# A change to a kernel

A Trainium2 kernel in Tile. Each change is traced through the code before it is run; then its result is given, and at the end why.

## The inputs

From the reference program:

~~~python
D_MODEL = 1024
BATCH = 1
SEQ = 4096
DEPTH = 1
DEC_BATCH = 8
DEC_SEQ = 1
PAST_LEN = 4096
PAGE_SIZE = 128
A_HEADS = 4
A_DK = 128
A_DV = 128
A_WIDTH = A_HEADS * A_DV
A_QKV = 3 * A_WIDTH
CONV_W = 4
CHUNK = 64
B_HEADS = 8
B_KV_HEADS = 2
B_HD = 64
B_GROUP = B_HEADS // B_KV_HEADS
B_WIDTH = B_HEADS * B_HD
B_KV_WIDTH = B_KV_HEADS * B_HD
WINDOW = 128
BLOCK = 128
ROPE_THETA = 10000.0
MIX_WIDTH = A_WIDTH + B_WIDTH
DEEPNORM_ALPHA = (2 * DEPTH) ** 0.25
DEEPNORM_BETA = (8 * DEPTH) ** -0.25
LN_EPS = 1e-5
RMS_EPS = 1e-6
L2_EPS = 1e-6
OFF_A_QKV = 0
OFF_A_Z = OFF_A_QKV + A_QKV
OFF_A_BETA = OFF_A_Z + A_WIDTH
OFF_A_DECAY = OFF_A_BETA + A_HEADS
OFF_B_Q = OFF_A_DECAY + A_HEADS
OFF_B_K = OFF_B_Q + B_WIDTH
OFF_B_V = OFF_B_K + B_KV_WIDTH
OFF_B_Z = OFF_B_V + B_KV_WIDTH
PROJ_COLS = OFF_B_Z + B_WIDTH
kernel_name = "hymba_gdn_swa_sink_decode_step"
~~~

The reference program's inputs, by name, type and shape:

~~~text
x_prompt: float32 [1, 4096, 1024]
x_sample: float32 [8, 1, 1024]
state_conv: float32 [1, 8, 3, 1536]
state_delta: float32 [1, 8, 4, 128, 128]
cache_swa_k: float32 [1, 8, 128, 2, 64]
cache_swa_v: float32 [1, 8, 128, 2, 64]
c_prompt: float32 [1, 1024]
c_sample: float32 [8, 1024]
w_ada: float32 [1, 1024, 3072]
b_ada: float32 [1, 3072]
w_in: float32 [1, 1024, 3336]
conv_w: float32 [1, 4, 1536]
a_log: float32 [1, 4]
dt_bias: float32 [1, 4]
norm_a: float32 [1, 128]
sinks: float32 [1, 8]
w_out: float32 [1, 1024, 1024]
ln_g: float32 [1, 1024]
ln_b: float32 [1, 1024]
~~~

## The kernel

This version passes the check below. Parts that the changes do not touch are left out, as marked.

~~~python
import numpy as np
import concourse.bass as bass
import concourse.tile as tile
import concourse.bacc as bacc
from concourse import mybir
from concourse.bass_utils import run_bass_kernel_spmd
from contextlib import ExitStack
F32 = mybir.dt.float32
F16 = mybir.dt.float16
BF16 = mybir.dt.bfloat16
AF = mybir.ActivationFunctionType
ALU = mybir.AluOpType
PSUM = bass.MemoryType.PSUM
DRAM = bass.MemoryType.DRAM
D = 1024
NB = 8
OFF_AZ = 1536
OFF_BD = 2048
OFF_BQ = 2056
OFF_BK = 2568
OFF_BZ = 2824
WS = 64.0
IWS = 1.0 / WS
ALPHA = 2.0 ** 0.25
# ... lines 25 to 27 left out
OUTS = ["y_prompt", "y_sample", "conv_p", "delta_p", "swa_k_p", "swa_v_p",
        "conv_s", "delta_s", "swa_k_s", "swa_v_s"]
def body(ctx, tc, I, O, seq):
    nc = tc.nc
    NS = seq // 256
    NT = seq // 128
    pe, act, dve, pool, sp = nc.tensor, nc.scalar, nc.vector, nc.gpsimd, nc.sync
    def mm(out, l, r, st=True, sp_=True):
        pe.matmul(out, l, r, start=st, stop=sp_)
    cst = ctx.enter_context(tc.tile_pool(name="cst", bufs=1))
    dr = ctx.enter_context(tc.tile_pool(name="dr", bufs=1, space=DRAM))
    cf = cst.tile([128, 704], F32, name="cf")
    act.dma_start(cf, I["cf"])
    ident = cf[:, 0:128]
    ones = cf[:, 256:384]
    lv0 = cf[:, 384:640]
    c16 = cst.tile([128, 256], F16, name="c16")
    pool.dma_start(c16, I["c16"])
    id16 = c16[:, 0:128]
    triU = c16[:, 128:256]
    cb = cst.tile([128, 256], BF16, name="cb")
    dve.tensor_copy(cb[:, 0:128], ident)
    dve.tensor_copy(cb[:, 128:256], cf[:, 128:256])
    idb = cb[:, 0:128]
    negm = cb[:, 128:256]
    half_neg = cf[:, 640:672]
    half_pos = cf[:, 672:704]
    smc = cst.tile([128, 20], F32, name="smc")
    pool.dma_start(smc[:, 0:4], I["a_log"][0:1, :].to_broadcast([128, 4]))
    pool.dma_start(smc[:, 4:8], I["dt_bias"][0:1, :].to_broadcast([128, 4]))
    pool.dma_start(smc[:, 8:16], I["sinks"][0:1, :].to_broadcast([128, 8]))
    nega = cst.tile([128, 4], F32, name="nega")
    act.activation(nega, smc[:, 0:4], AF.Exp)
# ... lines 61 to 63 left out
    shiftT = cst.tile([128, 8, 9], F32, name="shiftT")
    scaleT = cst.tile([128, 8, 9], F32, name="scaleT")
    gateT = cst.tile([128, 8, 9], F32, name="gateT")
    cols = cst.tile([128, 128], F32, name="cols")
    cw64 = cst.tile([128, 12], F32, name="cw64")
    hsT = cst.tile([128, 8, 16], F16, name="hsT")
    fS = cst.tile([128, NT, 4], F32, name="fS")
    msT = cst.tile([128, 8, 8], F32, name="msT")
    def cwj(j, blk):
        return cols[:, 24 + 12 * j + blk:25 + 12 * j + blk]
    normc = cols[:, 72:73]
    hD = dr.tile([NS, 128, 4096], F16, name="hD")
    oD = dr.tile([NT, 128, 512], F32, name="oD")
    wD = dr.tile([6, 2, 128, 1024], F16, name="wD")
    wS = dr.tile([2, 8, 128, 3584], F16, name="wS")
    bD = dr.tile([NT, 128, 512], F32, name="bD")
    D1 = [dr.tile([32, 1024], F32, name=f"D1_{i}") for i in range(2)]
    D2 = [dr.tile([32, 1024], F32, name=f"D2_{i}") for i in range(2)]
    wv = I["w_in"][0].rearrange("(k p) c -> p k c", p=128)
    av = I["w_ada"][0].rearrange("(k p) c -> p k c", p=128)
    def softplus_ops(t, x, out, shape, nm):
        ab = t.tile(shape, F32, name=nm + "ab", bufs=2)
        dve.scalar_tensor_tensor(ab, x, -1.0, x, op0=ALU.mult, op1=ALU.max)
        u = t.tile(shape, F32, name=nm + "u", bufs=2)
        act.activation(u, ab, AF.Exp, scale=-1.0)
        p = t.tile(shape, F32, name=nm + "p", bufs=2)
        dve.tensor_scalar(p, u, LOG1P[-1], None, op0=ALU.mult)
        for c in LOG1P[-2::-1]:
            dve.scalar_tensor_tensor(p, p, c, u, op0=ALU.add, op1=ALU.mult)
        dve.scalar_tensor_tensor(out, x, 0.0, p, op0=ALU.max, op1=ALU.add)
    hpx = ctx.enter_context(ExitStack())
    hp = hpx.enter_context(tc.tile_pool(name="hp", bufs=2))
    with ExitStack() as p1:
        w1a = p1.enter_context(tc.tile_pool(name="w1a", bufs=1))
        w1b = p1.enter_context(tc.tile_pool(name="w1b", bufs=1))
        wf = p1.enter_context(tc.tile_pool(name="wf", bufs=2))
        w1p = p1.enter_context(tc.tile_pool(name="w1p", bufs=1))
        stg = p1.enter_context(tc.tile_pool(name="stg", bufs=2))
        wk = p1.enter_context(tc.tile_pool(name="wk", bufs=2))
        sml = p1.enter_context(tc.tile_pool(name="sml", bufs=2))
        pga = p1.enter_context(tc.tile_pool(name="pga", bufs=1, space=PSUM))
        pxt = p1.enter_context(tc.tile_pool(name="pxt", bufs=1, space=PSUM))
        pst = p1.enter_context(tc.tile_pool(name="pst", bufs=1, space=PSUM))
        pj = p1.enter_context(tc.tile_pool(name="pj", bufs=2, space=PSUM))
        pgi = p1.enter_context(tc.tile_pool(name="pgi", bufs=3, space=PSUM))
        def tr_ps(shape, dt=F32):
            return pst.tile(shape, dt, name="tr")
        def xt_ps(shape, dt=F32):
            return pxt.tile(shape, dt, name="xt")
        def load_x(s):
            xs = []
            for a in range(2):
                x = wf.tile([128, D], F32, name="x", bufs=2)
                sp.dma_start(x, I["x_prompt"][0, s * 256 + a * 128:s * 256 + (a + 1) * 128, :])
                xs.append(x)
            return xs
        def xt_tr(xs, pools, kps=range(4)):
            out = []
            for kp, p in zip(kps, pools):
                ps = p.tile([128, 2, 256], F32, name={id(pxt): "xt", id(pj): "pj"}.get(id(p), "tr"))
                for kk in range(2):
                    k = 2 * kp + kk
                    for a in range(2):
                        pe.transpose(ps[:, kk, a * 128:(a + 1) * 128], xs[a][:, k * 128:(k + 1) * 128], ident)
                out.append(ps)
            return out
        nbig = [0]
        def big():
            nbig[0] += 1
            return wk.tile([128, 1024], F32, name=("Aqk", "Kd", "Vn")[nbig[0] % 3], bufs=2)
        def ada(i):
            st = big()
            sp.dma_start(st, I["w_ada"][0, i // 2 * 128:i // 2 * 128 + 128, i % 2 * 1024:i % 2 * 1024 + 1024])
            return st
        adas = [ada(i) for i in range(6)]
        rows = wf.tile([128, 128], F32, name="dec", bufs=2)
# ... lines 140 to 143 left out
        crow = wf.tile([9, D], F32, name="th", bufs=1)
        act.dma_start(crow[0:1, :], I["c_prompt"])
        act.dma_start(crow[1:9, :], I["c_sample"])
        xs_rows = wk.tile([8, D], F32, name="U", bufs=1)
        sp.dma_start(xs_rows, I["x_sample"].rearrange("b o d -> (b o) d"))
        xs = load_x(0)
        ps = tr_ps([128, 8, 9])
        for k in range(8):
            pe.transpose(ps[:, k, :], crow[:, k * 128:(k + 1) * 128], ident[0:9, 0:9])
        cT = w1p.tile([128, 8, 9], F32, name="cT")
        dve.tensor_copy(cT, ps)
        cT16 = w1p.tile([128, 2, 8, 9], F16, name="cT16")
        dve.tensor_copy(cT16[:, 0], cT)
        dve.tensor_sub(cT16[:, 1], cT, cT16[:, 0])
        ps = tr_ps([128, 128])
        pe.transpose(ps, rows, ident)
        dve.tensor_copy(cols, ps)
        dve.tensor_scalar(cw64, cols[:, 60:72], IWS, None, op0=ALU.mult)
        def gate_cols():
            part, dst, one = 2, gateT, 1.0
            for blk in range(8):
                cc = part * 8 + blk
                ps = xt_ps([128, 9])
                for hf in range(2):
                    st = stg.tile([128, 4, 256], F32, name="stg")[:, 0:2].rearrange("p a (b c) -> p (a b) c", c=128)
                    sp.dma_start(st, av[:, 4 * hf:4 * hf + 4, cc * 128:(cc + 1) * 128])
                    for k in range(4):
                        mm(ps, st[:, k, :], cT[:, 4 * hf + k, :], hf + k == 0, hf + k == 4)
                dve.tensor_scalar(dst[:, blk, :], ps, cols[:, cc:cc + 1], one, op0=ALU.add, op1=ALU.add)
                yield
        def split(dst_h, dst_l, src):
            act.activation(dst_h, src, AF.Copy, scale=WS)
            dve.scalar_tensor_tensor(dst_l, src, WS, dst_h, op0=ALU.mult, op1=ALU.subtract)
        rps = [pgi.tile([9, 512], F32, name="pgi") for _ in range(3)] + [pga.tile([9, 512], F32, name="pga")]
        xp = xt_tr(xs, (pj, pj, pxt, pst))
        for k in range(8):
            w16 = wk.tile([128, 2, 2, 1024], F16, name="kqv", bufs=2)
            for z in range(2):
                st = adas[2 * k + z] if 2 * k + z < 6 else ada(2 * k + z)
                split(w16[:, z, 0], w16[:, z, 1], st)
                for ci, wi in ((0, 0), (1, 0), (0, 1)):
                    for q in range(2):
                        mm(rps[2 * z + q], cT16[:, ci, k, :], w16[:, z, wi, q * 512:(q + 1) * 512],
                           k == 0 and ci + wi == 0, k == 7 and wi == 1)
        arow = wk.tile([9, 2048], F32, name="kqv", bufs=2)
        for q in range(4):
            if q % 2 == 0:
                act.activation(arow[:, q * 512:(q + 1) * 512], rps[q], AF.Copy, scale=IWS)
            else:
                dve.tensor_scalar(arow[:, q * 512:(q + 1) * 512], rps[q], IWS, None, op0=ALU.mult)
        ps = pgi.tile([128, 16, 9], F32, name="pgi")
        for b in range(16):
            pe.transpose(ps[:, b, :], arow[:, b * 128:(b + 1) * 128], ident[0:9, 0:9])
# ... lines 197 to 199 left out
        ps = pgi.tile([128, 8, 8], F32, name="pgi")
        for k in range(8):
            pe.transpose(ps[:, k, :], xs_rows[:, k * 128:(k + 1) * 128], ident[0:8, 0:8])
        hs32 = wk.tile([128, 8, 8], F32, name="ut", bufs=1)
        dve.tensor_mul(hs32, ps, scaleT[:, :, 1:9])
# ... lines 205 to 208 left out
        def load_w1(g):
            t = (w1a if g < 8 else w1b).tile([128, 2, 8, 128], F16, name=f"w1_{g}")
            st = big().rearrange("p (k c) -> p k c", k=8)
            sp.dma_start(st, wv[:, :, g * 128:(g + 1) * 128])
            split(t[:, 0], t[:, 1], st)
            w1[g] = t
        wbd = w1p.tile([128, 8, 16], F16, name="wbd")
        wbd32 = wk.tile([128, 8, 8], F32, name="r", bufs=1)
        def load_bd():
            sp.dma_start(wbd32, wv[:, :, OFF_BD:OFF_BD + 8])
            split(wbd[:, :, 0:8], wbd[:, :, 8:16], wbd32)
        hist = w1p.tile([128, 12, 3], F32, name="hist")
        dve.memset(hist, 0.0)
        S = w1p.tile([128, 4, 128], F32, name="S")
        dve.memset(S, 0.0)
        VTd = [w1p.tile([128, 8, 128], F32, name=f"VTd{i}") for i in range(1)]
        XE = [w1p.tile([128, 2, 4, 128], F16, name=f"XE{i}") for i in range(1)]
        XZ = [w1p.tile([128, 2, 4, 128], F16, name=f"XZ{i}") for i in range(1)]
        V64 = [w1p.tile([128, 2, 4, 64], F16, name=f"V64{i}") for i in range(1)]
        VR = [w1p.tile([128, 2, 4, 64], F16, name=f"VR{i}") for i in range(1)]
        for t in VTd + XE + XZ + V64 + VR:
            pool.memset(t, 0.0)
        def xt(s, xs, pre=()):
            hT = hp.tile([128, 2, 8, 256], F16, name="hT", bufs=2)
            for kp in range(4):
                ps = pre[kp] if kp < len(pre) else xt_tr(xs, (pxt,), (kp,))[0]
                h32 = wf.tile([128, 2, 256], F32, name="h32", bufs=2)
                for kk in range(2):
                    k = 2 * kp + kk
                    if pre and kk == 1:
                        dve.tensor_scalar(h32[:, kk], ps[:, kk], scaleT[:, k, 0:1], shiftT[:, k, 0:1],
                                          op0=ALU.mult, op1=ALU.add)
# ... lines 241 to 247 left out
        def front(s, hT, ahead):
# ... lines 249 to 254 left out
            bdS = sml.tile([128, 2, 16], F32, name="bdS")
            act.activation(bdS, bd, AF.Copy, scale=IWS)
            x8 = sml.tile([128, 2, 8], F32, name="x8")
            dve.tensor_add(x8, bdS[:, :, 0:8], bdS[:, :, 8:16])
            be = sml.tile([128, 2, 4], F32, name="be")
            act.activation(be, x8[:, :, 0:4], AF.Tanh, scale=0.5)
            dve.tensor_scalar(be, be, 1.0, 0.5, op0=ALU.add, op1=ALU.mult)
            xd = sml.tile([128, 2, 4], F32, name="xd")
            dve.tensor_add(xd, x8[:, :, 4:8], dtb[:, None, :].to_broadcast([128, 2, 4]))
            g = sml.tile([128, 2, 4], F32, name="g")
# ... lines 265 to 267 left out
            g16 = sml.tile([128, 2, 8], F16, name="g16")
# ... lines 269 to 274 left out
            G = sml.tile([128, 4, 8], F32, name="G")
# ... lines 276 to 278 left out
            eGl = sml.tile([128, 2, 4], F32, name="eGl")
            decs = []
            for c in range(2):
                dec = wf.tile([128, 4, 128], F32, name="dec", bufs=2)
                pg = pga.tile([128, 4, 128], F32, name="pga")
# ... lines 284 to 293 left out
            kqv = wk.tile([128, 8, 256], F32, name="kqv", bufs=2)
            vv = wf.tile([128, 4, 256], F32, name="vv", bufs=1)
            U = wk.tile([128, 8, 128], F32, name="U", bufs=1)
            U16 = wk.tile([128, 2, 8, 128], F16, name="U16", bufs=1)
            Aqk = wk.tile([128, 8, 128], F32, name="Aqk", bufs=2)
            Kd = wk.tile([128, 8, 128], F32, name="Kd", bufs=2)
            Vn = wk.tile([128, 8, 128], F32, name="Vn", bufs=2)
            sse = sml.tile([128, 2, 8], F32, name="sse")
            sc = sml.tile([128, 6, 8], F32, name="sc")
            junk = wf.tile([128, 128], F32, name="junk", bufs=1)
            def group(grp, dst):
                for pr in range(2):
                    b0 = grp * 4 + pr * 2
                    u = wf.tile([128, 2, 259], F32, name="u", bufs=3)
                    pool.tensor_copy(u[:, :, 0:3], hist[:, b0:b0 + 2, :])
                    ps = pj.tile([128, 2, 256], F32, name="pj")
                    for b2 in range(2):
                        n = 0
                        w = w1[b0 + b2]
                        for k in range(8):
                            for wi, hi in ((0, 0), (0, 1), (1, 0)):
                                mm(ps[:, b2, :], w[:, wi, k, :], hT[:, hi, k, :], n == 0, n == 23)
                                n += 1
                    act.activation(u[:, :, 3:259], ps, AF.Copy, scale=IWS)
                    for b2 in range(2):
# ... lines 319 to 321 left out
                        for j in range(3):
                            dve.scalar_tensor_tensor(d, u[:, b2, j:j + 256], cwj(j, blk), d,
                                                     op0=ALU.mult, op1=ALU.add)
                    pool.tensor_copy(hist[:, b0:b0 + 2, :], u[:, :, 256:259])
                th = wf.tile([128, 4, 256], F32, name="th", bufs=1)
                act.activation(th, dst, AF.Tanh, scale=0.5)
                dve.scalar_tensor_tensor(dst, th, 1.0, dst, op0=ALU.add, op1=ALU.mult)
            group(1, kqv[:, 4:8])
            for c in range(2):
                pk = tr_ps([128, 4, 128])
                for h in range(4):
                    pe.transpose(pk[:, h, :], kqv[:, 4 + h, c * 128:(c + 1) * 128], ident)
                for h in range(4):
                    m = 4 * c + h
# ... lines 336 to 338 left out
            dve.tensor_scalar(sc[:, 5], sse[:, 1], 0.25, None, op0=ALU.mult)
            pool.tensor_tensor(sc[:, 0], sc[:, 5], half_pos[:, 0:8], op=ALU.pow)
            dve.reciprocal(sc[:, 1], sse[:, 1])
            dve.tensor_mul(sc[:, 2], be.rearrange("p a b -> p (a b)"), sc[:, 1])
# ... lines 343 to 345 left out
            for c in range(2):
                cs = slice(c * 128, (c + 1) * 128)
                for hp in range(2):
                    pa = pga.tile([128, 2, 2, 128], F32, name="pga")
# ... lines 350 to 378 left out
        def lanes(s, U):
# ... lines 380 to 384 left out
            LU = w1p.tile([128, 32, 32], F32, name="LU", bufs=1)
            for cg in range(4):
                sp.dma_start(LU[32 * cg:32 * cg + 32].rearrange("p a b -> p (a b)"), d1)
            LV = w1p.tile([128, 8, 32], F32, name="LV", bufs=1)
            dve.tensor_copy(LV.rearrange("p a b -> p (a b)"), lv0)
            lt = w1p.tile([128, 8, 32], F32, name="lt", bufs=1)
# ... lines 391 to 404 left out
            vt16 = w1p.tile([128, 2, 8, 2, 32], F16, name="vt16")
# ... lines 406 to 410 left out
        def gdn_inv(c, U16, vt, vt16):
            V = wk.tile([128, 4, 128], F32, name="V", bufs=2)
            Vo = wk.tile([128, 2, 4, 2, 32], F16, name="Vo", bufs=1)
            xe, xz, v64, vr = XE[0], XZ[0], V64[0], VR[0]
            m0 = 4 * c
            def mm3(out, l, r):
                for n, (a, b) in enumerate(P3):
                    mm(out, l(a), r(b), n == 0, n == 2)
            def sub(dst, src):
                act.activation(dst[0], src, AF.Copy)
                dve.tensor_sub(dst[1], src, dst[0])
            pb = pgi.tile([128, 4, 128], F32, name="pgi")
# ... lines 423 to 427 left out
            px = pgi.tile([128, 4, 2, 32], F32, name="pgi")
# ... lines 429 to 431 left out
            pv = pgi.tile([128, 4, 2, 32], F32, name="pgi")
# ... lines 433 to 437 left out
            pt = pgi.tile([128, 4, 128], F32, name="pgi")
# ... lines 439 to 441 left out
            p2 = pgi.tile([128, 4, 64], F32, name="pgi")
# ... lines 443 to 445 left out
            p3 = pgi.tile([128, 4, 64], F32, name="pgi")
# ... lines 447 to 450 left out
        def gdn_c(s, c, kqv, G, sc, Aqk, Kd, Vn, eGl, V):
            cs = slice(c * 128, (c + 1) * 128)
            m0 = 4 * c
            pk = pgi.tile([128, 4, 128], F32, name="pgi")
            for h in range(4):
                mm(pk[:, h, :], kqv[:, 4 + h, cs], S[:, h, :])
            r = wk.tile([128, 4, 128], F32, name="r", bufs=1)
# ... lines 458 to 460 left out
            pq = pgi.tile([128, 4, 128], F32, name="pgi")
            for h in range(4):
                mm(pq[:, h, :], kqv[:, h, cs], S[:, h, :])
            oq = wk.tile([128, 4, 128], F32, name="oq", bufs=2)
            for h in range(4):
                act.activation(oq[:, h, :], pq[:, h, :], AF.Copy, scale=G[:, 0, m0 + h:m0 + h + 1])
            pw = pgi.tile([128, 4, 128], F32, name="pgi")
            for h in range(4):
                mm(pw[:, h, :], V[:, h, :], r[:, h, :])
            ut = wk.tile([128, 4, 128], F32, name="ut", bufs=1)
            dve.tensor_mul(ut, pw, sc[:, 2, m0:m0 + 4][:, :, None].to_broadcast([128, 4, 128]))
            pS = pgi.tile([128, 4, 128], F32, name="pgi")
# ... lines 473 to 477 left out
            po = pgi.tile([128, 4, 128], F32, name="pgi")
# ... lines 479 to 482 left out
            ss = sml.tile([128, 4], F32, name="ss")
# ... lines 484 to 488 left out
        def prep(i):
            i, hf = divmod(i, 2)
            st = stg.tile([128, 4, 256], F32, name="stg")[:, 0:2].rearrange("p a (b c) -> p (a b) c", c=128)
            sp.dma_start(st, wv[:, 4 * hf:4 * hf + 4, OFF_BQ + 128 * i:OFF_BQ + 128 * i + 128])
            t = stg.tile([128, 4, 2, 256], F16, name="wt", bufs=1)
            t2 = t[:, 0:2].rearrange("p a b (c d) -> p a (b c) d", d=128)
            split(t2[:, 0], t2[:, 1], st)
            sp.dma_start(wD[i, hf], t2.rearrange("p a k c -> p (a k c)"))
        def prep_s(i):
            blk, r = divmod(i, 8)
            u, kp = divmod(r, 2)
            b = stg.tile([128, 4, 256], F32, name="stg")
# ... lines 501 to 519 left out
            t = stg.tile([128, 3, 256], F32, name="stt", bufs=1)
            def split_s(w, src):
                act.activation(w[:, :, 0], src, AF.Copy)
                pool.tensor_tensor(w[:, :, 1], src, w[:, :, 0], op=ALU.subtract)
            def diff(o, x, y):
                pool.tensor_tensor(o, x, y, op=ALU.subtract)
# ... lines 526 to 529 left out
            w = stg.tile([128, 4, 2, 256], F16, name="wt", bufs=1)
            split_s(w, b)
            sp.dma_start(wS[blk, r][:, 0:2048], w.rearrange("p a b c -> p (a b c)"))
            w = stg.tile([128, 4, 2, 256], F16, name="wt", bufs=1)
            split_s(w[:, 0:3], t)
            sp.dma_start(wS[blk, r][:, 2048:3584], w[:, 0:3].rearrange("p a b c -> p (a b c)"))
        def dec_a():
# ... lines 537 to 544 left out
            ul = dt_.tile([128, 12, 8], F32, name="ul", bufs=1)
            us = dt_.tile([128, 12, 8], F32, name="us", bufs=1)
# ... lines 547 to 553 left out
            bds = dt_.tile([8, 16], F32, name="bds", bufs=1)
            act.activation(bds, bd, AF.Copy, scale=IWS)
            bdx = dt_.tile([8, 8, 8], F32, name="bdx", bufs=1)
            b8 = dt_.tile([8, 8], F32, name="b8", bufs=1)
# ... lines 558 to 561 left out
            be = dt_.tile([128, 4, 8], F32, name="dbe", bufs=1)
            act.activation(be, rp[:, 0:4, :], AF.Tanh, scale=0.5)
            dve.tensor_scalar(be, be, 1.0, 0.5, op0=ALU.add, op1=ALU.mult)
            xd = dt_.tile([128, 4, 8], F32, name="dxd", bufs=1)
            dve.tensor_add(xd, rp[:, 4:8, :], dtb[:, :, None].to_broadcast([128, 4, 8]))
            g = dt_.tile([128, 4, 8], F32, name="dg", bufs=1)
            softplus_ops(sml, xd, g, [128, 4, 8], "dsp")
            dve.tensor_mul(g, g, nega[:, :, None].to_broadcast([128, 4, 8]))
            eg = dt_.tile([128, 4, 8], F32, name="deg", bufs=1)
            act.activation(eg, g, AF.Exp)
            yield
            crs = [wf.tile([24, 1024], F32, name="x", bufs=2) for _ in range(2)]
# ... lines 574 to 580 left out
            cbuf = dt_.tile([128, 12, 8, 3], F32, name="cbuf", bufs=1)
            act.activation(cbuf.rearrange("p a b j -> p a (b j)"), cps, AF.Copy)
            y = dt_.tile([128, 12, 8], F32, name="dy", bufs=1)
            y2 = dt_.tile([128, 12, 8], F32, name="dy2", bufs=1)
# ... lines 585 to 592 left out
            cns = [wf.tile([8, 1024], F32, name="x", bufs=2) for _ in range(2)]
# ... lines 594 to 601 left out
            sqp = dt_.tile([128, 12, 8], F32, name="dsq", bufs=1)
# ... lines 603 to 605 left out
            rn = dt_.tile([64, 2], F32, name="drn", bufs=1)
# ... lines 607 to 610 left out
            kq = dt_.tile([128, 4, 8, 2], F32, name="dkq", bufs=1)
# ... lines 612 to 614 left out
            prod = dt_.tile([128, 4, 8], F32, name="dprod", bufs=1)
# ... lines 616 to 618 left out
            qk = dt_.tile([128, 4, 8], F32, name="dqk", bufs=1)
            dve.tensor_copy(qk, qkp)
            oT = dt_.tile([128, 4, 8], F32, name="doT", bufs=1)
            yield
            for b in range(8):
                Sb = wk.tile([128, 4, 128], F32, name="Sb", bufs=1)
# ... lines 625 to 628 left out
                t1 = sml.tile([128, 4], F32, name="dt1")
                dl = sml.tile([128, 4], F32, name="ddl")
# ... lines 631 to 646 left out
            osq = dt_.tile([128, 4, 8], F32, name="dosq", bufs=1)
# ... lines 648 to 650 left out
            of = dt_.tile([32, 2], F32, name="dof", bufs=1)
# ... lines 652 to 664 left out
        def ahead(s):
            if s < NS:
                nxt[0] = xt(s, load_x(s))
# ... lines 668 to 687 left out
        hr = w1p.tile([36, 128], F32, name="hr")
# ... lines 689 to 691 left out
    with ExitStack() as p2:
        wzp = p2.enter_context(tc.tile_pool(name="wzp", bufs=1, side="right", **W2))
        wz = wzp.tile([128, 8, 7, 2, 2, 128], F16, name="wz")
        lnp = p2.enter_context(tc.tile_pool(name="lnp", bufs=1, side="right", **W2))
        gateB = lnp.tile([128, D], F32, name="gateB")
        lng = lnp.tile([128, D], F32, name="lng")
        lnb = lnp.tile([128, D], F32, name="lnb")
        zt = lnp.tile([128, 8, 8], F32, name="ezt")
        p2a = p2.enter_context(ExitStack())
        w2a = p2a.enter_context(tc.tile_pool(name="w2a", bufs=1, **W2))
        wa = p2a.enter_context(tc.tile_pool(name="wa", bufs=2, **W2))
        wk = p2a.enter_context(tc.tile_pool(name="wk2", bufs=2, **W2))
        sml = p2a.enter_context(tc.tile_pool(name="sml2", bufs=2, **W2))
        pst = p2.enter_context(tc.tile_pool(name="pst2", bufs=2, side="right", space=PSUM, **W2))
        pso = p2a.enter_context(tc.tile_pool(name="pso", bufs=1, side="right", space=PSUM, **W2))
        pss = p2a.enter_context(tc.tile_pool(name="pss", bufs=2, side="right", space=PSUM, **W2))
        pjx = p2a.enter_context(ExitStack())
        ptq = pjx.enter_context(tc.tile_pool(name="ptq", bufs=1, space=PSUM, **W2))
        pj = pjx.enter_context(tc.tile_pool(name="pj2", bufs=2, space=PSUM, **W2))
        def tr_ps(shape, dt=F32):
            return pst.tile(shape, dt, name="tr")
        def load2(s):
            hT = hp.tile([128, 2, 8, 256], F16, name="hT", bufs=2)
            sp.dma_start(hT.rearrange("p a k t -> p (a k t)"), hD[s])
            return hT
        hTs = [load2(0)]
        wkv, wq = [w2a.tile([128, n, 2, 2, 4, 128], F16, name=nm) for n, nm in ((2, "wkv"), (4, "wq"))]
        for w, u0, n in ((wkv, 4, 2), (wq, 0, 4)):
            sp.dma_start(w.rearrange("p u f a k c -> p u f (a k c)"), wD[u0:u0 + n].rearrange("u f p x -> p u f x"))
        swam = w2a.tile([128, 256], F32, name="swam")
        sp.dma_start(swam, I["swam"])
        def rope(dst, src, cs, n, nh, t):
            cb_ = cs[0:n, None, None, 0:32].to_broadcast([n, nh, 2, 32])
            sb_ = cs[0:n, None, 32:64].to_broadcast([n, nh, 32])
            dve.tensor_mul(dst, src, cb_)
            dve.tensor_mul(t[:, :, 0, :], src[:, :, 1, :], sb_)
            dve.tensor_mul(t[:, :, 1, :], src[:, :, 0, :], sb_)
            dve.tensor_sub(dst[:, :, 0, :], dst[:, :, 0, :], t[:, :, 0, :])
            dve.tensor_add(dst[:, :, 1, :], dst[:, :, 1, :], t[:, :, 1, :])
        kv16 = {}
        def tile2(i, hT):
            a = i % 2
            ts = slice(a * 128, (a + 1) * 128)
            cs = sml.tile([128, 64], F32, name="cs")
            sp.dma_start(cs, I["rope"][i * 128:(i + 1) * 128, :])
            def prj(dst, w):
                n = 0
                for k in range(8):
                    for hi, wi in ((0, 0), (0, 1), (1, 0)):
                        mm(dst.rearrange("p (u c) -> p u c", c=128), hT[:, hi, k, ts], w[:, :, k // 4, wi, k % 4, :],
                           n == 0, n == 23)
                        n += 1
            pkv = pj.tile([128, 2, 2, 64], F32, name="pj")
            prj(pkv.rearrange("p a b c -> p (a b c)"), wkv)
            pq = pj.tile([128, 8, 2, 32], F32, name="pj")
            prj(pq.rearrange("p a b c -> p (a b c)"), wq)
            kr = wa.tile([128, 2, 2, 32], F32, name="kr", bufs=1)
            kt = wa.tile([128, 2, 2, 32], F32, name="kt", bufs=1)
            rope(kr, pkv[:, 0].rearrange("p a (b c) -> p a b c", b=2), cs, 128, 2, kt)
            v = wa.tile([128, 2, 64], F32, name="v", bufs=1)
            act.activation(v, pkv[:, 1], AF.Copy, scale=IWS)
            v16 = wa.tile([128, 2, 2, 64], F16, name="v16", bufs=4)
# ... lines 754 to 756 left out
            ks = wa.tile([128, 2, 2, 2, 64], F16, name="ks", bufs=1)
# ... lines 758 to 763 left out
            pkt = ptq.tile([128, 4, 128], F16, name="tq")
            for z in range(4):
                pe.transpose(pkt[:, z, :], ks[:, z // 2, z % 2].rearrange("p a b -> p (a b)"), id16)
            kT = wa.tile([128, 2, 2, 128], F16, name="kT", bufs=3)
            act.activation(kT.rearrange("p a b c -> p (a b) c"), pkt, AF.Copy)
            qr = wa.tile([128, 8, 2, 32], F32, name="qr", bufs=1)
            qt = wa.tile([128, 8, 2, 32], F32, name="qt", bufs=1)
            rope(qr, pq, cs, 128, 8, qt)
            qs = wa.tile([128, 8, 2, 64], F16, name="qs", bufs=1)
# ... lines 773 to 775 left out
            pqt = ptq.tile([128, 8, 128], F16, name="tq")
            for h in range(8):
                pe.transpose(pqt[:, h, :], qs[:, h].rearrange("p a b -> p (a b)"), id16)
            qT = wa.tile([128, 8, 128], F16, name="qT", bufs=2)
# ... lines 780 to 784 left out
            Sm = wk.tile([128, 8, 256], F32, name="Sm", bufs=1)
            mx = sml.tile([128, 8], F32, name="mx")
            for hq in range(4):
                pS = pss.tile([128, 2, 256], F32, name="pS")
# ... lines 789 to 801 left out
            nm = sml.tile([128, 8], F32, name="nm")
            dve.tensor_scalar(nm, mx, -1.0, None, op0=ALU.mult)
            sm_ = sml.tile([128, 8], F32, name="sm")
# ... lines 805 to 807 left out
            es = sml.tile([128, 8], F32, name="es")
# ... lines 809 to 811 left out
            ri = sml.tile([128, 8], F32, name="ri")
            dve.reciprocal(ri, sm_)
            yield
            po = pso.tile([128, 8, 64], F32, name="po")
            for h in range(8):
                kv = h // 4
                if h % 2 == 0:
# ... lines 819 to 822 left out
                    PT = wk.tile([128, 2, 2, 2, 128], F16, name="PT", bufs=2)
# ... lines 824 to 833 left out
            ob = wk.tile([128, 4, 2, 64], F32, name="ob", bufs=2)
# ... lines 835 to 837 left out
        def chan(dst, wts):
            n = len(wts)
            for j, (wh, wl, k) in enumerate(wts):
                mm(dst, wh, hsT[:, k, :], j == 0, False)
            for j, (wh, wl, k) in enumerate(wts):
                mm(dst[:, 0:8], wl, hsT[:, k, 0:8], False, j == n - 1)
        def dec_b1(T):
# ... lines 845 to 850 left out
            tl = T.tile([128, 6, 8], F32, name="etl")
            pr = T.tile([128, 6, 8], F32, name="epr")
            act.activation(tl, ps[:, :, 8:16], AF.Copy, scale=IWS)
            dve.scalar_tensor_tensor(pr, ps[:, :, 0:8], IWS, tl, op0=ALU.mult, op1=ALU.add)
            rs_ = T.tile([8, 6, 128], F32, name="ers")
# ... lines 856 to 860 left out
            cs = T.tile([8, 64], F32, name="ecs")
            sp.dma_start(cs, I["rope"][seq:seq + 1, :].to_broadcast([8, 64]))
            qr = wa.tile([8, 8, 2, 32], F32, name="qr", bufs=1)
            kr = T.tile([8, 2, 2, 32], F32, name="ekr")
            t_ = wa.tile([8, 8, 2, 32], F32, name="qt", bufs=1)
            rope(qr, rs_[:, 0:4].rearrange("p a (b c d) -> p (a b) c d", b=2, c=2), cs, 8, 8, t_)
            rope(kr, rs_[:, 4].rearrange("p (b c d) -> p b c d", b=2, c=2), cs, 8, 2, t_[:, 0:2])
            vr = T.tile([8, 128], F32, name="evr")
# ... lines 869 to 871 left out
            qv = T.tile([8, 4, 2, 64], F32, name="eqv")
# ... lines 873 to 876 left out
            Qz = T.tile([128, 576], F32, name="eQz")
# ... lines 878 to 884 left out
            kn = T.tile([128, 8], F32, name="ekn")
            dve.tensor_copy(kn, pk_)
            yield
            ps_s = pso.tile([64, 129], F32, name="po")
            Vc = T.tile([128, 8, 128], F32, name="eVc")
            for b in range(8):
                kc = T.tile([128, 128], F32, name="ekc", bufs=2)
# ... lines 892 to 895 left out
                kT = T.tile([128, 129], F32, name="ekT", bufs=2)
# ... lines 897 to 899 left out
            sk = T.tile([64, 1], F32, name="esk")
            for b in range(8):
                sp.dma_start(sk[8 * b:8 * b + 8, :], I["sinks"].rearrange("o h -> h o"))
            P = T.tile([64, 129], F32, name="eP")
            dve.tensor_scalar(P, ps_s, 0.125, None, op0=ALU.mult)
            mx = T.tile([64, 4], F32, name="emx")
# ... lines 906 to 917 left out
            PT = T.tile([128, 2, 64], F32, name="ePT")
            dve.tensor_copy(PT, ppt)
            pov = pso.tile([128, 64], F32, name="po")
            for b in range(8):
                mm(pov[:, 8 * b:8 * b + 8], Vc[:, b, :], PT[:, 0, 8 * b:8 * b + 8])
            ob = T.tile([128, 8, 8], F32, name="eob")
# ... lines 924 to 930 left out
        def start2(i):
            if i < NT:
                if i % 2 == 0 and i > 0:
                    hTs[0] = load2(i // 2)
                tiles[i] = tile2(i, hTs[0])
                next(tiles[i])
        def loadS(w, blk):
            sp.dma_start(w.rearrange("p r q a k c -> p r (q a k c)"), wS[blk].rearrange("r p x -> p r x"))
        B11, T3, B21, B22, T1, T2, T4 = range(7)
        def tmp():
            return s2.tile([128, 4, 128], F32, name="t", bufs=4)
        def ztmp():
            return zp.tile([128, 4, 128], F32, name="zt3", bufs=3)
        def split3(src, pool_):
            q = pool_.tile([128, 2, 4, 128], F16, name="S", bufs=4)
            act.activation(q[:, 0], src, AF.Copy)
            dve.tensor_sub(q[:, 1], src, q[:, 0])
            return q
        def padd(o, x, y, sgn):
            pool.tensor_tensor(o, x, y, op=ALU.add if sgn > 0 else ALU.subtract)
        def block(W, A11, A12, A22, S, done, last=False):
            def prod(A, q):
                dst = ppp.tile([128, 512], F32, name="pp")
                n = 0
                for k in range(4):
                    for hi, wi in ((0, 0), (0, 1), (1, 0)):
                        mm(dst.rearrange("p (u c) -> p u c", c=128), A[:, hi, k, :], W[:, k // 2::2, q, wi, k % 2, :],
                           n == 0, n == 11)
                        n += 1
                return dst
            def ut():
                return zp.tile([128, 512], F32, name="u", bufs=4)
# ... lines 963 to 993 left out
        def layer_norm(r, n, last, eps=1e-5):
            st = sml.tile([128, 2, 6], F32, name="bst")
            mv = sml.tile([128, 2], F32, name="bmv")
# ... lines 997 to 999 left out
            rs = sml.tile([128, 2], F32, name="rs")
# ... lines 1001 to 1009 left out
        def z_sums(s):
            hT = zp.tile([128, 2, 8, 256], F16, name="hT2", bufs=1)
            sp.dma_start(hT.rearrange("p a k t -> p (a k t)"), hD[s])
            def A(t, k, hl):
                return hT[:, hl, 4 * k:4 * k + 4, 128 * t:128 * t + 128]
# ... lines 1015 to 1033 left out
        def z_block(s):
            z = zq[s] = {}
            def done(t, ch, src):
                zs = z[t, ch] = zp.tile([128, 512], F32, name="zs", bufs=4)
                act.activation(zs, src, AF.Silu, scale=IWS)
            block(wz, *hq.pop(s), done)
        def load_o(s):
            o = []
            for t in range(2):
                oa = zp.tile([128, 512], F32, name="oa", bufs=2)
                sp.dma_start(oa, oD[2 * s + t])
                ob = zp.tile([128, 4, 2, 64], F32, name="ob", bufs=2)
                sp.dma_start(ob.rearrange("p j a d -> p (j a d)"), bD[2 * s + t])
                o.append((oa, ob))
            oq_[s] = o
        def mixes(s):
            z = zq.pop(s)
            m = []
            for t, (oa, ob) in enumerate(oq_.pop(s)):
                for h in range(4):
                    hs = slice(h * 128, (h + 1) * 128)
                    dve.scalar_tensor_tensor(oa[:, hs], oa[:, hs], fS[:, 2 * s + t, h:h + 1], z[t, 0][:, hs],
                                             op0=ALU.mult, op1=ALU.mult)
                dve.tensor_mul(ob, ob, z[t, 1].rearrange("p (a j d) -> p j a d", a=2, j=4))
                m.append((oa, ob.rearrange("p j a d -> p (j a d)")))
            return m
        def mix_quads(m, last=False):
            f, A = {}, {}
            sp_ = zp if last else s2
            if last:
                spare = zp.tile([128, 2, 8, 256], F16, name="hT2", bufs=1).rearrange("p a k t -> p (a k t)")
            for t, c in ((1, 0), (1, 1), (0, 0), (0, 1)):
# ... lines 1066 to 1070 left out
                if (t, c) != (1, 0):
                    if last:
                        q = spare[:, 1024 * len(A):1024 * len(A) + 1024].rearrange("p (a k t) -> p a k t", a=2, k=4)
                    else:
                        q = s2.tile([128, 2, 4, 128], F16, name="A", bufs=3)
# ... lines 1076 to 1087 left out
        def out_block(s, Q):
            x = {}
            last = s == NS - 1
            for t in (0, 1):
                for c in range(2):
                    x[t, c] = (zp.tile([128, 512], F32, name="zs", bufs=4) if last else
                               s2.tile([128, 512], F32, name="x3", bufs=4))
# ... lines 1095 to 1097 left out
            def done(t, ch, C):
                (dve if last else pool).tensor_tensor(C, C, gateB[:, 512 * ch:512 * ch + 512], op=ALU.mult)
                dve.scalar_tensor_tensor(x[t, ch], x[t, ch], ALPHA, C, op0=ALU.mult, op1=ALU.add)
                got.append((t, ch))
                if (t, 1 - ch) in got:
                    layer_norm((x[t, 0], x[t, 1]), 128, last and t == 0)
                    for c in range(2):
                        sp.dma_start(O["y_prompt"][0, s * 256 + 128 * t:s * 256 + 128 * t + 128,
                                                   512 * c:512 * c + 512], x[t, c])
            block(wo, *Q, done, last)
        def dec_b2():
            def q4(W, b, qs_, rows, cols):
                return [(W[:, 2 * b + k // 2, q, 0, k % 2, cols], W[:, 2 * b + k // 2, q, 1, k % 2, cols], 4 * r + k)
                        for q, r in zip(qs_, rows) for k in range(4)]
# ... lines 1112 to 1120 left out
            tl = sml.tile([128, 8, 8], F32, name="etl2", bufs=1)
            pr = sml.tile([128, 8, 8], F32, name="epr2", bufs=1)
# ... lines 1123 to 1126 left out
            m16 = sml.tile([128, 8, 16], F16, name="em16", bufs=1)
# ... lines 1128 to 1142 left out
            for q in range(2):
                qsl = slice(q * 512, (q + 1) * 512)
                xr = s2.tile([8, 512], F32, name="x3", bufs=4)
                sp.dma_start(xr, I["x_sample"].rearrange("b o d -> (b o) d")[:, qsl])
                p_ = tr_ps([8, 4, 128])
                for b in range(4):
                    pe.transpose(p_[:, b, :], tl[:, 4 * q + b, :], ident)
                dve.scalar_tensor_tensor(xr, xr, ALPHA, p_.rearrange("p a b -> p (a b)"), op0=ALU.mult, op1=ALU.add)
                r.append(xr)
# ... lines 1152 to 1159 left out
        dec = dec_b1(decp.enter_context(tc.tile_pool(name="decp", bufs=1, side="right", **W2)))
        for i in range(NT):
            next(tiles[i])
            start2(i + 2)
            next(tiles.pop(i), None)
            if i >= 2 and dec is not None:
                if next(dec, 0) == 0:
                    dec = None
                    decp.close()
            if i == 2:
# ... lines 1170 to 1172 left out
                for q in range(2):
                    gp = tr_ps([128, 4, 128])
                    for b in range(4):
                        mm(gp[:, b, :], gateT[:, 4 * q + b, 0:1].to_broadcast([128, 128]), ident)
                    act.activation(gateB[:, q * 512:(q + 1) * 512], gp.rearrange("p a b -> p (a b)"), AF.Copy,
                                   scale=IWS)
            if i == max(NT - 4, 2):
# ... lines 1180 to 1183 left out
                zp = p2.enter_context(tc.tile_pool(name="zp", bufs=1, side="right", **W2))
# ... lines 1185 to 1187 left out
        with ExitStack() as px:
            ppp = px.enter_context(tc.tile_pool(name="ppz", bufs=3, space=PSUM, **W2))
# ... lines 1190 to 1192 left out
        wop = p2.enter_context(tc.tile_pool(name="wop", bufs=1, **W2))
        wo = wop.tile([128, 8, 7, 2, 2, 128], F16, name="wo")
        loadS(wo, 1)
        s2 = p2.enter_context(tc.tile_pool(name="s2", bufs=1, **W2))
        sml = p2.enter_context(tc.tile_pool(name="sml3", bufs=2, **W2))
        ppp = p2.enter_context(tc.tile_pool(name="ppp", bufs=6, space=PSUM, **W2))
# ... lines 1199 to 1203 left out
        Q = mix_quads(m)
        for s in range(NS):
# ... lines 1206 to 1216 left out
            Q = Qn
            if s >= min(1, NS - 1):
                next(dec, None)
        for _ in dec:
            pass
def host_consts(seq):
    cf = np.zeros((128, 704), np.float32)
    i = np.arange(128)
    cf[:, 0:128] = np.eye(128)
    cf[:, 128:256] = np.where(i[:, None] > i[None, :], -1e30, 0.0)
    cf[:, 256:384] = 1.0
    lane = np.zeros((128, 8, 32), np.float32)
    for p in range(128):
        for jj in range(8):
            lane[p, jj, 4 * jj + p // 32] = 1.0
    cf[:, 384:640] = lane.reshape(128, 256)
    cf[:, 640:672] = -0.5
    cf[:, 672:704] = 0.5
    swam = np.zeros((128, 256), np.float32)
    swam[:, 0:128] = np.where(i[None, :] >= i[:, None], 0.0, -1e30)
    swam[:, 128:256] = np.where(i[None, :] <= i[:, None], 0.0, -1e30)
    c16 = np.zeros((128, 256), np.float16)
    c16[:, 0:128] = np.eye(128)
    c16[:, 128:256] = i[:, None] <= i[None, :]
    half = 32
    inv = np.float32(1.0) / (10000.0 ** (np.arange(half) / half)).astype(np.float32)
    pos = np.concatenate([np.arange(seq), [4096]]).astype(np.float32)
    ang = (pos[:, None] * inv[None, :].astype(np.float32)).astype(np.float32)
    rope = np.concatenate([np.cos(ang), np.sin(ang)], 1).astype(np.float32) * np.float32(IWS)
    return {"cf": cf, "c16": c16, "rope": rope, "swam": swam}
def kernel(**inputs):
    arrays = {k: np.ascontiguousarray(v) for k, v in inputs.items()}
    seq = arrays["x_prompt"].shape[1]
    shapes = {"y_prompt": arrays["x_prompt"].shape, "y_sample": arrays["x_sample"].shape,
# ... lines 1251 to 1256 left out
    I, feed = {}, {}
    for k, v in arrays.items():
        feed[f"in_{k}_dram"] = v
        I[k] = nc.dram_tensor(f"in_{k}_dram", v.shape, mybir.dt.from_np(v.dtype), kind="ExternalInput").ap()
    O = {k: nc.dram_tensor(f"out_{k}_dram", shapes[k], F32, kind="ExternalOutput").ap() for k in OUTS}
# ... lines 1262 to 1267 left out
~~~

## The check

Each version is built for the chip and then run in the instruction-level simulator with its race detector on. The run must end, and the outputs must be finite and agree with the reference within bounds. A version can fail by a data race, a semaphore race, a deadlock, NaN or inf, wrong values, a read of memory that it has not written, or a refusal by the build. The simulator fills memory that was never written with NaN and refuses most reads of bytes that still belong to an earlier tile. Tile gives a tile its slot at its first write; tiles of one tag take their slots in the order in which the code first writes them, while other ready work may be reordered; a deadlock over slots is found when the kernel is built.

## Change 1, to the kernel above

~~~diff
--- before.py
+++ after.py
@@ -36,8 +36,8 @@
         pe.matmul(out, l, r, start=st, stop=sp_)
     cst = ctx.enter_context(tc.tile_pool(name="cst", bufs=1))
     dr = ctx.enter_context(tc.tile_pool(name="dr", bufs=1, space=DRAM))
-    cf = cst.tile([128, 704], F32, name="cf")
-    act.dma_start(cf, I["cf"])
+    cf = cst.tile([128, 713], F32, name="cf")
+    act.dma_start(cf[:, 0:128], I["cf"][:, 0:128])
     ident = cf[:, 0:128]
     ones = cf[:, 256:384]
     lv0 = cf[:, 384:640]
@@ -136,14 +136,15 @@
             sp.dma_start(st, I["w_ada"][0, i // 2 * 128:i // 2 * 128 + 128, i % 2 * 1024:i % 2 * 1024 + 1024])
             return st
         adas = [ada(i) for i in range(6)]
+        crow = wf.tile([9, D], F32, name="th", bufs=1)
+        act.dma_start(crow[0:1, :], I["c_prompt"])
+        act.dma_start(crow[1:9, :], I["c_sample"])
         rows = wf.tile([128, 128], F32, name="dec", bufs=2)
         dve.memset(rows, 0.0)
         act.dma_start(rows[0:24, :], I["b_ada"][0].rearrange("(a b) -> a b", b=128))
         act.dma_start(rows[24:72, :], I["conv_w"][0].rearrange("j (a b) -> (j a) b", b=128))
         act.dma_start(rows[72:73, :], I["norm_a"])
-        crow = wf.tile([9, D], F32, name="th", bufs=1)
-        act.dma_start(crow[0:1, :], I["c_prompt"])
-        act.dma_start(crow[1:9, :], I["c_sample"])
+        act.dma_start(cf[:, 128:], I["cf"][:, 128:])
         xs_rows = wk.tile([8, D], F32, name="U", bufs=1)
         sp.dma_start(xs_rows, I["x_sample"].rearrange("b o d -> (b o) d"))
         xs = load_x(0)
@@ -152,9 +153,9 @@
             pe.transpose(ps[:, k, :], crow[:, k * 128:(k + 1) * 128], ident[0:9, 0:9])
         cT = w1p.tile([128, 8, 9], F32, name="cT")
         dve.tensor_copy(cT, ps)
-        cT16 = w1p.tile([128, 2, 8, 9], F16, name="cT16")
-        dve.tensor_copy(cT16[:, 0], cT)
-        dve.tensor_sub(cT16[:, 1], cT, cT16[:, 0])
+        cT16 = w1p.tile([128, 8, 18], F16, name="cT16")
+        dve.tensor_copy(cT16[:, :, 0:9], cT)
+        dve.tensor_sub(cT16[:, :, 9:18], cT, cT16[:, :, 0:9])
         ps = tr_ps([128, 128])
         pe.transpose(ps, rows, ident)
         dve.tensor_copy(cols, ps)
@@ -174,18 +175,18 @@
         def split(dst_h, dst_l, src):
             act.activation(dst_h, src, AF.Copy, scale=WS)
             dve.scalar_tensor_tensor(dst_l, src, WS, dst_h, op0=ALU.mult, op1=ALU.subtract)
-        rps = [pgi.tile([9, 512], F32, name="pgi") for _ in range(3)] + [pga.tile([9, 512], F32, name="pga")]
+        rps = [pgi.tile([18, 512], F32, name="pgi") for _ in range(3)] + [pga.tile([18, 512], F32, name="pga")]
         xp = xt_tr(xs, (pj, pj, pxt, pst))
         for k in range(8):
             w16 = wk.tile([128, 2, 2, 1024], F16, name="kqv", bufs=2)
             for z in range(2):
                 st = adas[2 * k + z] if 2 * k + z < 6 else ada(2 * k + z)
                 split(w16[:, z, 0], w16[:, z, 1], st)
-                for ci, wi in ((0, 0), (1, 0), (0, 1)):
+                for wi, m in ((0, 18), (1, 9)):
                     for q in range(2):
-                        mm(rps[2 * z + q], cT16[:, ci, k, :], w16[:, z, wi, q * 512:(q + 1) * 512],
-                           k == 0 and ci + wi == 0, k == 7 and wi == 1)
-        arow = wk.tile([9, 2048], F32, name="kqv", bufs=2)
+                        mm(rps[2 * z + q][0:m], cT16[:, k, 0:m], w16[:, z, wi, q * 512:(q + 1) * 512],
+                           k + wi == 0, k == 7 and wi == 1)
+        arow = wk.tile([18, 2048], F32, name="kqv", bufs=2)
         for q in range(4):
             if q % 2 == 0:
                 act.activation(arow[:, q * 512:(q + 1) * 512], rps[q], AF.Copy, scale=IWS)
@@ -193,7 +194,7 @@
                 dve.tensor_scalar(arow[:, q * 512:(q + 1) * 512], rps[q], IWS, None, op0=ALU.mult)
         ps = pgi.tile([128, 16, 9], F32, name="pgi")
         for b in range(16):
-            pe.transpose(ps[:, b, :], arow[:, b * 128:(b + 1) * 128], ident[0:9, 0:9])
+            mm(ps[:, b, :], arow[:, b * 128:(b + 1) * 128], cf[0:18, 704:713])
         dve.tensor_add(shiftT, ps[:, 0:8, :], cols[:, 0:8, None].to_broadcast([128, 8, 9]))
         dve.scalar_tensor_tensor(scaleT, ps[:, 8:16, :], 1.0, cols[:, 8:16, None].to_broadcast([128, 8, 9]),
                                  op0=ALU.add, op1=ALU.add)
@@ -1220,7 +1221,9 @@
         for _ in dec:
             pass
 def host_consts(seq):
-    cf = np.zeros((128, 704), np.float32)
+    cf = np.zeros((128, 713), np.float32)
+    cf[0:9, 704:713] = np.eye(9)
+    cf[9:18, 704:713] = np.eye(9)
     i = np.arange(128)
     cf[:, 0:128] = np.eye(128)
     cf[:, 128:256] = np.where(i[:, None] > i[None, :], -1e30, 0.0)
~~~

### Trace

**Step 1. The hunks in order.**
- Hunk 1: the `cf` tile (pool `cst`, bufs=1) grows from 704 to 713 columns. The ACT-queue load of all of it becomes `act.dma_start(cf[:, 0:128], I["cf"][:, 0:128])`.
- Hunk 2: `crow` (tag `th`) and its two loads move ahead of `rows` (tag `dec`). A new `act.dma_start(cf[:, 128:], I["cf"][:, 128:])` follows the loads of `rows`.
- Hunk 3: `cT16` changes from [128,2,8,9] to [128,8,18], high part in 0:9 and low part in 9:18.
- Hunk 4: `rps` (three `pgi` banks, one `pga`) has 18 rows instead of 9. The three products per (z, q) become two, with m=18 and then m=9. `arow` (tag `kqv`) has 18 rows.
- Hunk 5: sixteen transposes become matmuls against `cf[0:18, 704:713]`.
- Hunk 6: `host_consts` builds 713 columns, with two stacked `eye(9)` blocks.

**Step 2. The `cf` split: who reads the bytes, and when?**
Columns 0:128 are written by the first DMA, before `dve.tensor_copy(cb[:, 0:128], ident)`. That copy is covered.
The next statement is `dve.tensor_copy(cb[:, 128:256], cf[:, 128:256])`. The diff does not touch it. It stands near the head of `body`, directly after `cb = cst.tile(...)`.
Question: does any write of `cf[:, 128:256]` precede it?
The printed writers of `cf` are the first DMA, columns 0 to 127, and the new second DMA, columns 128 to 712. The second one is inside `with ExitStack() as p1`, after the pools, the `adas` list, `crow` and `rows`, so it comes far later in the trace.
Between the first DMA and the copy every line is printed: slices for `ident`, `ones`, `lv0`, the load of `c16`, its slices, and the `cb` tile. None writes `cf` at column 128 or above.
The statement therefore reads 128 columns that nothing has written.

**Step 3. Could the scheduler put the late DMA first?**
Dependencies are recorded in program order from each tile's access history. The copy is a read traced before the write, so the pair is a write-after-read: the DMA of `cf[:, 128:]` must wait for the copy. The order is fixed the wrong way round, not raced.
The tile has had its slot since the first DMA wrote it, so slot placement does not refuse the copy. The bytes under columns 128:256 remain the simulator's never-written fill, NaN.

**Step 4. Where those bytes go.**
`negm = cb[:, 128:256]` should hold the -1e30 mask above zero. It would hold NaN permanently, since `cb` is copied once. The users of `negm` lie in left-out lines (`front` is partly left out), so its path to an output is not followed. The faulty read itself is printed and unconditional.

**Step 5. Other readers of `cf` above column 128.**
`ones`, `lv0`, `half_neg` and `half_pos` are only slices when they are named. `lv0` is read in `lanes` and `half_pos` in `front`, both called after the second DMA is traced. `cf[0:18, 704:713]` is read after it as well. The left-out lines 61 to 63 are not judged. For the printed readers, only the `cb` copy comes early.

**Step 6. Moved `crow`.**
Tag `th` has bufs=1 and tag `dec` has its own two slots, so swapping their first writes exchanges no slot within a tag. `crow[0:1]` and `crow[1:9]` are both written before the transposes over 9 rows. Those transposes use `ident[0:9, 0:9]`, which is in the first DMA. `rows` keeps its memset before its loads. Closed.

**Step 7. `cT16`.**
`dve.tensor_copy(cT16[:, :, 0:9], cT)` has shapes [128,8,9] on both sides. The subtraction fills 9:18 from `cT` minus the F16 high part. All 144 elements per partition are written, the same 288 bytes as before. `cT16[:, k, 0:18]` is a stationary operand with K=128 and 18 columns, and `[:, k, 0:9]` is the high part. Closed.

**Step 8. The accumulation by hand.**
k=0, z=0: wi=0, m=18, q=0 and 1, start true, on banks `rps[0]` and `rps[1]`. Then wi=1, m=9, start false. z=1 does the same on `rps[2]` and `rps[3]`.
k=3: both flags are false. k=7: wi=0 has stop false, wi=1 has stop true.
Rows 0:9 collect hi·Whi plus hi·Wlo, and rows 9:18 collect lo·Whi. The three old products are all present.
Does the narrower m=9 write disturb rows 9:17? The Trainium skill's PSUM page says that a write sets bits over the whole quadrant's columns but leaves inactive partitions' data untouched, and these bits are already set by the opening matmul. Rows 9:17 see no stop flag, and the same page says that flag has no observable hardware effect. The next m=18 write adds as intended.

**Step 9. Evacuation and fold.**
`arow` [18,2048] F32 takes 8192 bytes per partition, the size of `kqv` [128,8,256] F32. The four column ranges over 18 rows are all written by the two engines.
`mm(ps[:, b, :], arow[:, ...], cf[0:18, 704:713])` has K=18, M=128, N=9, with both operands F32 and starting at partition 0. Row r of the constant is one at column r for r<9 and at column r-9 for 9≤r<18, which adds the two halves.
Sixteen groups share the bank, each one matmul with start true. Clearing bits does not clear data, and no group continues afterwards, so the columns stay intact.

**Step 10. Space and host.**
`cf` grows by 36 bytes per partition, which is small. The host array has 713 columns and its two new blocks lie above the 672:704 block, so later assignments do not overwrite them. The lines of `kernel` that feed it are partly left out, and shapes come from `v.shape`.

**Step 11. Weighing.**
The matmul packing closes in arithmetic, flags and shapes. The fault is the copy of `cf[:, 128:256]` into `cb`, traced before the only DMA that writes those columns. It is certain on every schedule, because the dependency tracking pins the DMA behind the read. The first fault met is a read of never-written memory. NaN in the mask is the closest rival label.

Verdict before the run: it reads memory that it has not written, or goes out of bounds (chance of passing: 3 in 100).

### Result

The version read memory that it had not written, or went out of bounds.

~~~text
RuntimeError: Attempt to read data for sbuf tensor cf_60 (id: 6) accessed memory that's uninitialized
~~~

## Trying a fix

Step 2 found this fault. The message's `cf_60` is the `cf` tile, and its uninitialized bytes are columns 128 to 255, read by the second `cb` copy. A repair must trace that copy after the second DMA; moving it keeps the first load at 128 columns.

~~~diff
--- before.py
+++ after.py
@@ -48,5 +48,4 @@
     cb = cst.tile([128, 256], BF16, name="cb")
     dve.tensor_copy(cb[:, 0:128], ident)
-    dve.tensor_copy(cb[:, 128:256], cf[:, 128:256])
     idb = cb[:, 0:128]
     negm = cb[:, 128:256]
@@ -146,4 +145,5 @@
         act.dma_start(rows[72:73, :], I["norm_a"])
         act.dma_start(cf[:, 128:], I["cf"][:, 128:])
+        dve.tensor_copy(cb[:, 128:256], cf[:, 128:256])
         xs_rows = wk.tile([8, D], F32, name="U", bufs=1)
         sp.dma_start(xs_rows, I["x_sample"].rearrange("b o d -> (b o) d"))
~~~

The copy now follows the write of its source, so Tile makes it wait for the second DMA. `negm` is only a slice where it is named, and its users likely lie in `front`, which is traced later. No tile or byte is added. What remains is a left-out early reader of `cf` or `negm`, or a fault in the 18-row accumulation, whose rows 9 to 17 are not written by a matmul with the stop flag. Neither looks likely. Chance of passing: 88 in 100.

The patched version passed the check.

The run confirms the order, and the outputs built on the 18-row sums agree with the reference within bounds; the patched version was not run on a chip. It cures the fault and gives up no part of the change. "uninitialized bytes are columns 128 to 255": at the copy, 128 to 712 were unwritten. "A repair must trace": loading `cf[:, 0:256]` first would also serve. That the users of `negm` lie in `front` is a guess at left-out lines.

## Why change 1 failed

What decides the case is Tile's rule that conflicting accesses to a tile are ordered as they are traced: a DMA traced after a read of columns that it writes waits for that read and cannot supply it. The order of the two comes from the code. In the kernel before the change, `act.dma_start(cf, I["cf"])` wrote the whole tile ahead of both copies.

A chip would meet the fault too: `negm` would be made from whatever SBUF held in place of the mask, and no printed line copies it again. What that does to an output rests on left-out lines. Not run.

The trace in hindsight. The forecast before the first run was right. Step 2 decided it, and step 3 fixed the direction of the dependency. One detail of step 2 is off: the copy does not stand directly after `cb = cst.tile(...)`, since `dve.tensor_copy(cb[:, 0:128], ident)` stands between, and that line reads only columns 0 to 127. Recounted: 713 - 704 = 9 columns, 36 bytes; `cT16` 8 x 18 = 144 elements, 288 bytes; `arow` 2048 x 4 = 8192 bytes. Step 4 left the path of `negm` to an output open because its users are not printed, and step 5 left lines 61 to 63 unjudged; neither carries the finding. The patched version keeps the 18-row products and the fold by `cf[0:18, 704:713]`, so the simulator accepts what steps 7 to 9 closed; that settles nothing about a chip.

To carry over. When one load of a constant tile is split and part of it is moved later in the code, list every read of the moved columns between the old place and the new one, reads in unchanged lines included, since Tile orders a later-written DMA after them.
